# A change to a kernel

A Trainium2 kernel in raw Bass. Each change is traced through the code before it is run; then its result is given, and at the end why.

## The inputs

From the reference program:

~~~python
D_MODEL = 2048
BATCH = 1
SEQ = 256
DEPTH = 1
MIX_WIDTH = D_MODEL
GROUP_WIDTH = MIX_WIDTH // 4
HEAD_DIM = 128
N_HEADS_PER_MIXER = GROUP_WIDTH // HEAD_DIM
CHUNK = 128
SHORT_CONV = 3
CONFORMER_CONV = 31
POOL_WINDOWS = (2, 4, 8, 16)
POOL_GROUP = GROUP_WIDTH // len(POOL_WINDOWS)
D_FF = ((8 * D_MODEL // 3 + 255) // 256) * 256
PLE_DIM = 256
EPS = 1e-6
A_COLS = 2 * GROUP_WIDTH
B_COLS = 3 * GROUP_WIDTH
C_COLS = 2 * GROUP_WIDTH
D_COLS = GROUP_WIDTH
IN_COLS = A_COLS + B_COLS + C_COLS + D_COLS
N_MIXERS = 4
N_SWA = (DEPTH + 3) // N_MIXERS
N_RWKV = (DEPTH + 2) // N_MIXERS
N_MLSTM = (DEPTH + 1) // N_MIXERS
N_FOX = DEPTH // N_MIXERS
SWA_HEAD_DIM = 64
SWA_HEADS = D_MODEL // SWA_HEAD_DIM
SWA_KV_HEADS = SWA_HEADS // 8
SWA_GROUP = SWA_HEADS // SWA_KV_HEADS
SWA_WIDTH = SWA_HEADS * SWA_HEAD_DIM
SWA_KV_WIDTH = SWA_KV_HEADS * SWA_HEAD_DIM
SWA_IN = 2 * SWA_WIDTH + 2 * SWA_KV_WIDTH
SWA_WINDOW = 128
SWA_BLOCK = 128
REL_BUCKETS = 32
RWKV_N_MIX = 6
def setup_inputs(seed=0):
    out = dict(first_inputs(seed))
    for name, value in second_inputs(seed + 1).items():
        if name != "x":
            out[name + "_2"] = value
    return out
def setup_inputs(seed=0):
    import zlib
    import numpy as np
    out = dict(_drawn_inputs(seed))
    spreads = {}
    factors = {'sgu_ln_g': 5.931,
     'sgu_ln_b': 8.0,
     'sgu_b': 4.144,
     'cf_conv_b': 4.358,
     'cf_ln_g': 3.477,
     'cf_ln_b': 8.0,
     'norm_ple_g': 7.846,
     'rel_bias_2': 2.821,
     'swa_norm_2': 4.48,
     'swa_q_gain_2': 8.0,
     'swa_k_gain_2': 8.0,
     'swa_sinks_2': 32.509}
    for name, (base, spread) in spreads.items():
        noise = np.random.default_rng([zlib.crc32(name.encode()), seed]).standard_normal(out[name].shape)
        drawn = base * np.exp(spread * noise) if base else spread * noise
        out[name] = __import__('jax').numpy.asarray(drawn.astype(out[name].dtype))
    for name, factor in factors.items():
        out[name] = (out[name] * factor).astype(out[name].dtype)
    return out
~~~

## The kernel

This version passes the check below. Parts that the changes do not touch are left out, as marked.

~~~python
import numpy as np
from contextlib import ExitStack
import concourse.bass as bass
import concourse.mybir as mybir
F32 = mybir.dt.float32
F32R = mybir.dt.float32r
ALU = mybir.AluOpType
ACT = mybir.ActivationFunctionType
AX = mybir.AxisListType.X
P = 128
D = 2048
S = 256
T = S // P
CW = 512
NG = D // CW
KT = D // P
CK = 2
EPS = 1e-6
RAW = 8
SPL = 4
TAPS = 31
WINDOWS = (2, 4, 8, 16)
HD = 64
HG = 8
MASKED = -1e30
IN_ORDER = (6, 5, 2, 4, 3, 7, 1, 0)
U_G, U_A, U_H, U_CG, U_BG, U_D, U_V, U_U = range(8)
OUT_ROWS = (4, 6, 12, 14, 0, 2, 8, 10)
SWA_ORDER = (4, 0, 1, 2, 3, 5, 6, 7, 8)
UNITS = [(8, e) for e in "adadaaaa"]
UNITS += [(1, "a")] * 4
UNITS += [(8, "d")] * 4
FFN_UNIT = len(UNITS)
for _round in range(3):
    _pairs = 4 if _round < 2 else 3
    UNITS += [(8, "a"), (8, "d")] * _pairs
    UNITS += [(2 * _pairs, "d")] * 4
PLE_UNIT = len(UNITS)
UNITS += [(8, "a")] * 4
SWA_UNIT = len(UNITS)
UNITS += [(8, "a")] * 9
SO_UNIT = len(UNITS)
UNITS += [(8, "d")] * 4
START = [sum(n for n, _ in UNITS[:u]) for u in range(len(UNITS) + 1)]
PROJ_UNIT, OUT_UNIT = 8, 12
HALVES = "d" + "xx" * 4 + "d" + "dx" + "aa" + "aa" + "dd" + "aa" + "xx" + "dd" + "aa" + "xx"
H_MIX, H_X, H_VEC, H_INIT, H_HC, H_SC, H_BG, H_PZ, H_PO, H_CB, H_CN, H_OA = 0, 1, 9, 10, 12, 14, 16, 18, 20, 22, 24, 26
H_FFN = len(HALVES)
HALVES += "xx"
H_HID = len(HALVES)
HALVES += "xx" * 3
H_PLE = len(HALVES)
HALVES += "xx"
H_SWA = len(HALVES)
HALVES += "xx"
H_Q, H_PT, H_PV = {}, {}, {}
for _g in range(5):
    if _g == 0:
        H_Q[0] = len(HALVES)
        HALVES += "aa"
        continue
    q = _g - 1
    H_PT[q, 0] = len(HALVES); HALVES += "aa"
    H_PV[q, 0] = len(HALVES); HALVES += "d"
    H_PT[q, 1] = len(HALVES); HALVES += "aa"
    if _g < 4:
        H_Q[_g] = len(HALVES); HALVES += "aa"
    H_PV[q, 1] = len(HALVES); HALVES += "d"
    H_PT[q, 2] = len(HALVES); HALVES += "aa"
    H_PV[q, 2] = len(HALVES); HALVES += "d"
H_OG = len(HALVES)
HALVES += "xx"
T_FFN, T_HID, T_PLE, T_SWA, T_OG = 0, 3, 11, 14, 17
ROUNDS = ((0, 0, 8, 1), (1, 0, 4, 2), (1, 4, 4, 2))
BUSY = (35, 40, 47, 56, 57, 60, 61, 62, 63)
class Lap:
    def __init__(self, oct=0, a=0, d=0, h=0, turns=0):
        self.oct, self.a, self.d, self.h, self.turns = oct, a, d, h, turns
    @classmethod
    def at(cls, r, j=0):
        return cls(12 * r + 2 * j, 4 * r + j, 8 * r + j, 2 * r, 3 * r + j)
ONCE = Lap()
def bucket_rows():
    n = np.arange(3 * P)
    dist = n - (P - 1)
    valid = (dist >= 0) & (dist < P)
    dd = np.where(valid, dist, 0)
    exact = 16
    large = exact + (np.log(np.maximum(dd, 1).astype(np.float32) / exact) / np.log(P / exact)
                     * (32 - exact)).astype(np.int32)
    bucket = np.where(dd < exact, dd, np.minimum(large, 31))
    rows = np.zeros((33, 3 * P), np.float32)
    rows[bucket[valid], n[valid]] = 1.0
    rows[32, ~valid] = MASKED
    return rows
def pool_counts():
    return np.array([[min(t + 1, w) for w in WINDOWS for t in range(16)]], np.float32)
def build(nc, x, p, norm_mix_g, w_in, sgu_ln_g, sgu_ln_b, sgu_w, sgu_b, sc_conv_w, cf_conv_w,
          cf_conv_b, cf_ln_g, cf_ln_b, pool_w, pool_scale, w_out, norm_ffn_g, w_gate, w_up, w_down,
          norm_ple_g, w_ple_gate, w_ple_proj, final_norm_g, rel_bias, swa_norm, swa_w_in,
          swa_q_gain, swa_k_gain, swa_sinks, swa_w_out, buckets, counts, out, bias_rows):
    def rows(w):
        return w.rearrange("l (k p) n -> p (l k) n", p=P)
    win_v, wout_v, wg_v, wu_v, wd_v = map(rows, (w_in, w_out, w_gate, w_up, w_down))
    wpg_v, wpp_v, swi_v, swo_v = map(rows, (w_ple_gate, w_ple_proj, swa_w_in, swa_w_out))
    x_v = x.rearrange("b (t p) n -> p (b t) n", p=P)
    out_v = out.rearrange("b (t p) n -> p (b t) n", p=P)
    with ExitStack() as ctx:
        def sb(name, shape, dt=F32):
            return ctx.enter_context(nc.sbuf_tensor(name, shape, dt))
        def bank(name):
            return ctx.enter_context(nc.psum_tensor(name, [P, 512], F32))
        def sem(name):
            return ctx.enter_context(nc.semaphore(name))
        w_raw = sb("w_raw", [P, RAW, CK, CW])
        w_hi = sb("w_hi", [P, SPL, CK, CW], F32R)
        w_lo = sb("w_lo", [P, SPL, CK, CW], F32R)
        yh, yl = sb("yh", [P, KT, S], F32R), sb("yl", [P, KT, S], F32R)
        hh, hl = sb("hh", [P, KT, S], F32R), sb("hl", [P, KT, S], F32R)
        resid = sb("resid", [P, T, D])
        wide = sb("wide", [P, T, D])
        big = sb("big", [P, D])
        tile = [sb(f"tile{i}", [P, 1024]) for i in range(8)]
        def tok(i):
            return tile[i][:].rearrange("p (t n) -> p t n", t=T)
        def feat(i):
            return tile[i][:].rearrange("p (k n) -> p k n", k=4)
        ident = sb("ident", [P, P])
        vec = sb("vec", [P, 114])
        cw = sb("cw", [P, TAPS * 4])
        gfs = sb("gfs", [P, KT])
        gqk = sb("gqk", [P, 1])
        sinks = sb("sinks", [P, 32])
        rcount = sb("rcount", [P, 4, 16])
        first16 = sb("first16", [P, 4, 16])
        minus_half = sb("minus_half", [P, 16])
        ssq = sb("ssq", [P, 4, T, NG])
        ssq_x1 = sb("ssq_x1", [P, T])
        ms = sb("ms", [P, 12, 16])
        eps_ms = sb("eps_ms", [P, 12, 16])
        rs = sb("rs", [P, 12, 16])
        rr = sb("rr", [P, T])
        st = sb("st", [P, 8, 6])
        mv = sb("mv", [P, 8, 2])
        cst = sb("cst", [P, T, 6])
        cmv = sb("cmv", [P, T, 2])
        smx = sb("smx", [P, 12, 8])
        negm = sb("negm", [P, 12, 8])
        ssink = sb("ssink", [P, 12, 8])
        ssum = sb("ssum", [P, 12, 8])
        rden = sb("rden", [P, 12, 8])
        V_MIX, V_FFN, V_PLE, V_FIN, V_SWA = 0, 16, 32, 48, 64
        V_CB, V_LG, V_LB, V_SC, V_PS, V_SB, V_Q, V_K = 80, 84, 88, 92, 104, 108, 112, 113
        R_X, R_SGU, R_CONF, R_FFN, R_PLE, R_FIN, R_SWA, R_K, R_Q = range(9)
        acc = [[bank(f"acc{i}{t}") for t in range(T)] for i in range(2)]
        tp = [bank(f"tp{i}") for i in range(2)]
        sp = [bank(f"sp{i}") for i in range(2)]
        x_in = [sem(f"x_in{c}") for c in range(8)]
        mix_in = sem("mix_in")
# ... lines 160 to 193 left out
        expd = sem("expd")
        og_ready = sem("og_ready")
        last_bank = sem("last_bank")
        last_sums = sem("last_sums")
        turned = sem("turned")
        turned_hi = sem("turned_hi")
        turned_lo = sem("turned_lo")
        k_turned = sem("k_turned")
        stored = sem("stored")
        def wait_left(eng, u, lap=ONCE):
            e = UNITS[u][1]
            n = sum(1 for _, o in UNITS[:u + 1] if o == e)
            eng.wait_ge(left[e], n + (lap.a if e == "a" else lap.d))
        def wait_unit(eng, u, lap=ONCE):
            eng.wait_ge(used, START[u + 1] + 8 * lap.oct)
        def taker(h):
            return "a" if HALVES[h] == "a" else "d"
        def wait_half_left(eng, h, lap=ONCE):
            n = sum(1 for i in range(h + 1) if taker(i) == taker(h))
            eng.wait_ge(tp_left[taker(h)], n + (lap.h if taker(h) == "d" else 0))
        def wait_half(eng, h, lap=ONCE):
            eng.wait_ge(tp_ready, h + 1 + lap.h)
        def hi_count(h):
            return sum(1 for i in range(h + 1) if HALVES[i] == "x")
        def bank_of(h):
            return (sp if h in (H_X + 2, H_X + 3, H_X + 6, H_X + 7) else tp)[h % 2]
        def before(h):
            if h in (H_MIX, H_X, H_X + 2, H_X + 3):
                return None
            return h - 4 if H_X + 4 <= h <= H_X + 9 else h - 2
        def half_tile(h):
            return bank_of(h)[:].rearrange("p (k n) -> p k n", k=2)
# ... lines 226 to 246 left out
        TURN = 3
        def conv_operands(lag, f):
            col = 4 * (TAPS - 1 - lag) + f
            return feat(0)[:, f, 0:S - lag], cw[:, col:col + 1], vec[:, V_CB + f:V_CB + f + 1]
# ... lines 251 to 253 left out
            def load(s, view, k, col, lap=ONCE):
                if s >= RAW:
                    sp_.wait_ge(lo_ready, s - RAW + 1 + 8 * lap.oct)
                sp_.dma_start(w_raw[:, s % RAW], view[:, bass.ds(k, CK), bass.ds(col, CW)]).then_inc(
                    raw_in[s % RAW], 16)
# ... lines 259 to 272 left out
            def load_pair(s, col, lap=ONCE):
                for c in range(8):
                    load(s + c, wg_v, CK * c, col, lap)
                for c in range(8):
                    load(s + 8 + c, wu_v, CK * c, col, lap)
# ... lines 278 to 324 left out
            def rsqrt(k, src, n, scale):
                pool.wait_ge(want, k + 1)
                pool.tensor_scalar(eps_ms[:, k, 0:n], src, scale, EPS, ALU.mult, ALU.add).then_inc(eps_done, 1)
                pool.wait_ge(eps_done, k + 1)
                pool.tensor_tensor(rs[:, k, 0:n], eps_ms[:, k, 0:n], minus_half[:, 0:n], ALU.pow).then_inc(got, 1)
# ... lines 330 to 339 left out
            def load_bias(g):
                src = bass.AP(bias_rows.tensor, g * HG * 3 * P, [[1, P], [3 * P, HG], [1, 2 * P]])
                pool.dma_start(big[:].rearrange("p (h n) -> p h n", h=HG), src).then_inc(bias_in, 16)
# ... lines 343 to 354 left out
        def _(act):
            def split(s, lap=ONCE):
                act.wait_ge(raw_in[s % RAW], 16 * (s // RAW + 1) + 16 * lap.oct)
                if s >= SPL:
                    act.wait_ge(used, s - SPL + 1 + 8 * lap.oct)
                act.activation(w_hi[:, s % SPL], w_raw[:, s % RAW], ACT.Copy).then_inc(hi_ready, 1)
            def take(u, dst, func, scale, lap=ONCE):
                wait_unit(act, u, lap)
                for t in range(T):
                    s_ = scale if isinstance(scale, float) else scale[:, t:t + 1]
                    last = act.activation(dst[:, t], acc[u % 2][t][:], func, scale=s_)
                last.then_inc(left["a"], 1)
            def high(h, dst, gains=None, lap=ONCE, halves=2):
                for i in range(halves):
                    wait_half(act, h + i, lap)
                    if gains is None:
                        last = act.activation(dst[:, 2 * i:2 * i + 2], half_tile(h + i), ACT.Copy)
                    else:
                        for k in range(2):
                            last = act.activation(dst[:, 2 * i + k], half_tile(h + i)[:, k], ACT.Copy,
                                                  scale=gains[:, 2 * i + k:2 * i + k + 1])
                    last.then_inc(feat_hi, 1)
            def turned_high(n, dst, gains=None, lap=ONCE, turned_in=TURN):
                act.wait_ge(turned, n + 1 + lap.turns)
                if gains is None:
                    last = act.activation(dst, feat(turned_in), ACT.Copy)
                else:
                    for k in range(4):
                        last = act.activation(dst[:, k], feat(TURN)[:, k], ACT.Copy, scale=gains[:, k:k + 1])
                last.then_inc(turned_hi, 1)
            def ffn_turned_high(j):
                turned_high(T_FFN + j, yh[:, 4 * j:4 * j + 4], vec[:, V_FFN + 4 * j:V_FFN + 4 * j + 4])
            def ple_turned_high(j):
                turned_high(T_PLE + j, yh[:, 4 * j:4 * j + 4], vec[:, V_PLE + 4 * j:V_PLE + 4 * j + 4])
            def swa_turned_high(j):
                turned_high(T_SWA + j, hh[:, 4 * j:4 * j + 4], gfs[:, 4 * j:4 * j + 4])
            def copy(h, dst, scale=1.0):
                for i in range(2):
                    wait_half(act, h + i)
                    act.activation(dst[:, 512 * i:512 * (i + 1)], tp[(h + i) % 2][:], ACT.Copy,
                                   scale=scale).then_inc(tp_left["a"], 1)
            def square(row, j, junk=6):
                if row or j:
                    act.wait_ge(squares, 8 * row + 2 * j)
                for t in range(T):
                    act.activation(tok(junk)[:, t], resid[:, t, CW * j:CW * (j + 1)], ACT.Square,
                                   accum_out=ssq[:, row, t, j:j + 1]).then_inc(squares, 1)
# ... lines 402 to 405 left out
            for u in range(8):
                for c in range(8):
# ... lines 408 to 443 left out
                    if (u, c) == (7, 5):
                        high(H_PO, hh[:, 4:8], vec[:, V_PS:V_PS + 4])
            wide_v = wide[:]
            for j in range(4):
                split(START[PROJ_UNIT + j])
# ... lines 449 to 477 left out
            def pair(s, u, lap, kt=None, first=False, fresh=False):
                for c in range(16):
# ... lines 480 to 489 left out
                    if c == 11:
                        if first:
                            act.wait_ge(got, R_FFN + 1)
                        else:
                            wait_left(act, u - 1, lap)
                        take(u, tok(0), ACT.Silu, rf, lap)
            pair(START[FFN_UNIT], FFN_UNIT, ONCE, first=True)
            with act.Fori(0, 2) as r:
                with act.Fori(0, 3) as j:
                    pair(START[FFN_UNIT + 2], FFN_UNIT + 2, Lap.at(r, j), kt=j * 4)
                for d in range(4):
                    for c in range(8):
                        split(START[FFN_UNIT + 8 + d] + c, Lap.at(r))
                        if (d, c) == (0, 5):
                            high(H_HID, hh[:, 12:16], None, Lap.at(r))
                pair(START[FFN_UNIT + 12], FFN_UNIT + 12, Lap.at(r))
            base = FFN_UNIT + 26
            with act.Fori(0, 2) as j:
                lap = Lap(2 * j, j, j, 0, j)
                for c in range(16):
                    split(START[base] + c, lap)
                    if c == 9:
                        turned_high(T_HID + 6, hh[:, bass.ds(j * 4, 4)], None, lap)
                    if c == 11:
                        wait_left(act, base - 1, lap)
                        take(base, tok(0), ACT.Silu, rf, lap)
            for d in range(4):
                for c in range(6):
                    split(START[base + 4 + d] + c)
                    if (d, c) == (0, 5):
                        high(H_HID + 4, hh[:, 8:12])
                    if d and c == 4:
                        wait_left(act, base + 4 + d - 1)
                        square(2, d - 1)
                    if d >= 2 and c == 1:
                        ple_turned_high(d - 2)
            rp = rs[:, R_PLE]
            for j in range(NG):
                for c in range(8):
                    split(START[PLE_UNIT + j] + c)
                    if (j, c) == (0, 1):
                        ple_turned_high(2)
                    if j == 0 and c == 4:
                        wait_left(act, PLE_UNIT - 1)
                        square(2, 3)
                    if j == 0 and c == 5:
                        high(H_PLE, yh[:, 12:16], vec[:, V_PLE + 12:V_PLE + 16])
                    if j and c == 3:
                        if j == 1:
                            act.wait_ge(got, R_PLE + 1)
                        else:
                            act.wait_ge(x1_ready, j - 1)
                        take(PLE_UNIT + j - 1, tok(0), ACT.Sigmoid, rp)
                    if j and c == 4:
                        act.wait_ge(x1_ready, j)
                        square(3, j - 1)
                    if j >= 2 and c == 1:
                        swa_turned_high(j - 2)
            def exp(g, r):
                n = 3 * g + r
                _, h0, nh, nk = ROUNDS[r]
                act.wait_ge(smax, n + 1)
                sv = tile[(2, 6)[n % 2]][:].rearrange("p (h n) -> p h n", h=nh)
                for i in range(nh):
                    act.activation(sv[:, i], sv[:, i], ACT.Exp, bias=negm[:, n, i:i + 1],
                                   accum_out=ssum[:, n, i:i + 1])
                act.activation(ssink[:, n, 0:nh], ssink[:, n, 0:nh], ACT.Exp).then_inc(expd, 1)
            for v in range(9):
                for c in range(8):
                    split(START[SWA_UNIT + v] + c)
                    if (v, c) == (0, 1):
                        swa_turned_high(2)
                    if (v, c) == (0, 3):
                        act.wait_ge(x1_ready, 3)
                        take(PLE_UNIT + 3, tok(0), ACT.Sigmoid, rp)
                    if (v, c) == (0, 4):
                        act.wait_ge(x1_ready, 4)
                        square(3, 3)
                    if (v, c) == (0, 5):
                        high(H_SWA, hh[:, 12:16], gfs[:, 12:16])
                    if (v, c) in ((0, 7), (1, 0)):
                        t = v
                        act.wait_ge(x1_ready, 5)
                        act.activation(wide[:, t], resid[:, t], ACT.Square,
                                       accum_out=ssq_x1[:, t:t + 1]).then_inc(squares, 1)
                    if (v, c) == (1, 3):
                        act.wait_ge(prod, 2)
                        take(SWA_UNIT, tok(0), ACT.Copy, rr)
                    if c == 0 and 3 <= v <= 6:
                        copy(H_Q[v - 3], tile[4], gqk[:, 0:1])
                    if c == 1 and v >= 7:
                        turned_high(T_OG + v - 7, yh[:, 4 * (v - 7):4 * (v - 7) + 4], turned_in=5)
                    if c == 2 and 4 <= v <= 7:
                        copy(H_PT[v - 4, 2], tile[7])
                    if c == 2 and 3 <= v <= 6:
                        exp(v - 3, 0)
                    if c == 3 and 2 <= v <= 5:
                        take(SWA_UNIT + v - 1, tok(1), ACT.Copy, rr)
                    if c == 3 and v >= 6:
                        if v > 6:
                            act.wait_ge(og_ready, v - 6)
                        take(SWA_UNIT + v - 1, tok(1), ACT.Silu, rr)
                    if c == 4 and 3 <= v <= 6:
                        exp(v - 3, 1)
                    if c == 5 and 3 <= v <= 6:
                        copy(H_PT[v - 3, 0], tile[7])
                    if c == 6 and 3 <= v <= 6:
                        exp(v - 3, 2)
                    if c == 7 and 3 <= v <= 6:
                        copy(H_PT[v - 3, 1], tile[7])
            for j in range(NG):
                for c in range(8):
                    split(START[SO_UNIT + j] + c)
                    if (j, c) == (0, 1):
                        turned_high(T_OG + 2, yh[:, 8:12], turned_in=5)
                    if (j, c) == (0, 3):
                        act.wait_ge(og_ready, 3)
                        take(SO_UNIT - 1, tok(1), ACT.Silu, rr)
                    if (j, c) == (0, 5):
                        high(H_OG, yh[:, 12:16])
        @block.vector
        def _(dve):
            steps = [0]
            def step(ins):
                steps[0] += 1
                ins.then_inc(vstep, 1)
                dve.wait_ge(vstep, steps[0])
            def split(s, lap=ONCE):
                dve.wait_ge(hi_ready, s + 1 + 8 * lap.oct)
                dve.tensor_tensor(w_lo[:, s % SPL], w_raw[:, s % RAW], w_hi[:, s % SPL].bitcast(F32),
                                  ALU.subtract).then_inc(lo_ready, 1)
            def low(h, dst, hi, gains=None, lap=ONCE, halves=2):
                for i in range(halves):
                    dve.wait_ge(feat_hi, hi_count(h + i) + lap.h)
                    if gains is None:
                        last = dve.tensor_tensor(dst[:, 2 * i:2 * i + 2], half_tile(h + i),
                                                 hi[:, 2 * i:2 * i + 2].bitcast(F32), ALU.subtract)
                    else:
                        for k in range(2):
                            f = 2 * i + k
                            last = dve.scalar_tensor_tensor(dst[:, f], half_tile(h + i)[:, k], gains[:, f:f + 1],
                                                            hi[:, f].bitcast(F32), ALU.mult, ALU.subtract)
                    last.then_inc(tp_left["d"], 1)
            def turn(src, quarters, done=None, turn_in=TURN):
                for q in quarters:
                    for r in range(4):
                        block = src[P // 4 * q:P // 4 * (q + 1)].rearrange("p t (k r n) -> p t k r n", k=4, r=4)[:, :, :, r]
                        into = feat(turn_in)[P // 4 * r:P // 4 * (r + 1)].rearrange(
                            "p k (t q n) -> p t k q n", t=T, q=4)[:, :, :, q]
                        last = dve.transpose(into, block)
                if done is not None:
                    last.then_inc(done, 1)
            def turned_low(n, dst, hi, gains=None, lap=ONCE, turned_in=TURN):
                dve.wait_ge(turned_hi, n + 1 + lap.turns)
                if gains is None:
                    last = dve.tensor_tensor(dst, feat(turned_in), hi.bitcast(F32), ALU.subtract)
                else:
                    for k in range(4):
                        last = dve.scalar_tensor_tensor(dst[:, k], feat(TURN)[:, k], gains[:, k:k + 1],
                                                        hi[:, k].bitcast(F32), ALU.mult, ALU.subtract)
                last.then_inc(turned_lo, 1)
            def ffn_turned_low(j):
                q = slice(4 * j, 4 * j + 4)
                turned_low(T_FFN + j, yl[:, q], yh[:, q], vec[:, V_FFN + 4 * j:V_FFN + 4 * j + 4])
            def ple_turned_low(j):
                q = slice(4 * j, 4 * j + 4)
                turned_low(T_PLE + j, yl[:, q], yh[:, q], vec[:, V_PLE + 4 * j:V_PLE + 4 * j + 4])
            def swa_turned_low(j):
                q = slice(4 * j, 4 * j + 4)
                turned_low(T_SWA + j, hl[:, q], hh[:, q], gfs[:, q])
            def add_resid(u, j, lap=ONCE):
                wait_unit(dve, u, lap)
                for t in range(T):
                    cols = resid[:, t, CW * j:CW * (j + 1)]
                    last = dve.tensor_tensor(cols, acc[u % 2][t][:], cols, ALU.add)
                last.then_inc(left["d"], 1)
            def request(k, count):
                dve.wait_ge(squares, count)
                dve.tensor_reduce(ms[:, k, 0:T], ssq[:, {R_X: 0, R_FFN: 1, R_PLE: 2, R_FIN: 3}[k]], AX,
                                  ALU.add).then_inc(want, 1)
# ... lines 670 to 672 left out
            def conv_steps(lag):
                for f in range(4):
                    dst, (src, w_, bias) = feat(1)[:, f, lag:S], conv_operands(lag, f)
                    if lag == 0:
                        dve.tensor_scalar(dst, src, w_, bias, ALU.mult, ALU.add).then_inc(conv, 1)
                    else:
                        dve.wait_ge(conv, 4 * (lag - 1) + f + 1)
                        dve.scalar_tensor_tensor(dst, src, w_, dst, ALU.mult, ALU.add).then_inc(conv, 1)
            for u in range(8):
                for c in range(8):
# ... lines 683 to 727 left out
                    if (u, c) == (5, 0):
                        wait_half_left(dve, H_SC + 1)
                        for lag in range(3):
                            for f in range(4):
                                col = V_SC + 4 * (2 - lag) + f
                                src, dst = feat(4)[:, f, 0:S - lag], feat(5)[:, f, lag:S]
                                if lag == 0:
                                    last = dve.tensor_scalar(dst, src, vec[:, col:col + 1], None, ALU.mult)
                                else:
                                    last = dve.scalar_tensor_tensor(dst, src, vec[:, col:col + 1], dst, ALU.mult, ALU.add)
                            step(last)
# ... lines 739 to 802 left out
            for j in range(NG):
                for c in range(8):
# ... lines 805 to 822 left out
                    if j and c >= 4:
                        if c == 4:
                            wait_left(dve, OUT_UNIT + j - 1)
                        turn(resid[:, :, CW * (j - 1):CW * j], (c - 4,), turned if c == 7 else None)
                    if j >= 2 and c == 1:
                        ffn_turned_low(j - 2)
            rf = rs[:, R_FFN]
            def hidden(u, lap=ONCE):
                wait_left(dve, u, lap)
                wait_unit(dve, u + 1, lap)
                for t in range(T):
                    last = dve.scalar_tensor_tensor(tok(1)[:, t], acc[(u + 1) % 2][t][:], rf[:, t:t + 1],
                                                    tok(0)[:, t], ALU.mult, ALU.mult)
                last.then_inc(left["d"], 1)
            def pair(s, u, lap, before, n=None, kt=None, first=False):
                for c in range(16):
# ... lines 839 to 846 left out
                    if kt is not None and 5 <= c <= 8:
                        if c == 5:
                            wait_left(dve, u - 1, lap)
                        turn(tok(1), (c - 5,), turned if c == 8 else None)
                    if kt is not None and c == 9:
                        turned_low(n, hl[:, bass.ds(kt, 4)], hh[:, bass.ds(kt, 4)], None, lap)
# ... lines 853 to 872 left out
            for d in range(4):
                for c in range(6):
# ... lines 875 to 881 left out
                    if d and c >= 3:
                        if c == 3:
                            wait_left(dve, base + 4 + d - 1)
                        turn(resid[:, :, CW * (d - 1):CW * d], (c - 3,))
                    if d >= 2 and c == 0:
                        turn(resid[:, :, CW * (d - 2):CW * (d - 1)], (3,), turned)
                    if d >= 2 and c == 1:
                        ple_turned_low(d - 2)
            def add_gated(j):
                wait_left(dve, PLE_UNIT + j)
                step(dve.tensor_tensor(tok(0), tok(0), wide[:, :, CW * j:CW * (j + 1)], ALU.mult))
                cols = resid[:, :, CW * j:CW * (j + 1)]
                dve.tensor_tensor(cols, cols, tok(0), ALU.add).then_inc(x1_ready, 1)
            for j in range(NG):
                for c in range(8):
                    split(START[PLE_UNIT + j] + c)
                    if (j, c) == (0, 0):
                        turn(resid[:, :, 2 * CW:3 * CW], (3,), turned)
                    if (j, c) == (0, 1):
                        ple_turned_low(2)
# ... lines 902 to 908 left out
                    if j and c >= 4:
                        if c == 4:
                            dve.wait_ge(x1_ready, j)
                        turn(resid[:, :, CW * (j - 1):CW * j], (c - 4,), turned if c == 7 else None)
                    if j >= 2 and c == 1:
                        swa_turned_low(j - 2)
            def query_stats(g):
                dve.wait_ge(q_squares, g + 1)
                dve.tensor_reduce(ms[:, R_Q + g, :], tile[5][:].rearrange("p (h n) -> p h n", n=HD), AX,
                                  ALU.add).then_inc(want, 1)
            def softmax_max(g, r):
                n = 3 * g + r
                t, h0, nh, nk = ROUNDS[r]
                dve.wait_ge(scores, n + 1)
                if r == 0:
                    dve.wait_ge(got, R_Q + g + 1)
                    dve.wait_ge(bias_in, 16 * (g + 2))
                w = P * nk
                sv = tile[(2, 6)[n % 2]][:].rearrange("p (h n) -> p h n", h=nh)
                bias = big[:].rearrange("p (h n) -> p h n", h=HG)
                for i in range(nh):
                    src = sp[i % 2][:, w * (i // 2):w * (i // 2) + w]
                    h = h0 + i
                    last = dve.scalar_tensor_tensor(sv[:, i], src, rs[:, R_Q + g, 8 * t + h:8 * t + h + 1],
                                                    bias[:, h, 0:w][:, ::-1], ALU.mult, ALU.add)
                last.then_inc(scored, 1)
                dve.wait_ge(scored, n + 1)
                step(dve.tensor_reduce(smx[:, n, 0:nh], sv, AX, ALU.max))
                snk = sinks[:, HG * g + h0:HG * g + h0 + nh]
                step(dve.tensor_tensor(smx[:, n, 0:nh], smx[:, n, 0:nh], snk, ALU.max))
                dve.tensor_scalar(negm[:, n, 0:nh], smx[:, n, 0:nh], -1.0, None, ALU.mult)
                dve.tensor_tensor(ssink[:, n, 0:nh], snk, smx[:, n, 0:nh], ALU.subtract).then_inc(smax, 1)
            def weighted(g, r):
                n = 3 * g + r
                t, h0, nh, nk = ROUNDS[r]
                dve.wait_ge(expd, n + 1)
                step(dve.tensor_tensor(rden[:, n, 0:nh], ssum[:, n, 0:nh], ssink[:, n, 0:nh], ALU.add))
                step(dve.reciprocal(rden[:, n, 0:nh], rden[:, n, 0:nh]))
                h = H_PV[g, r]
                wait_half(dve, h)
                dst = wide[:, t, CW * g + HD * h0:CW * g + HD * (h0 + nh)].rearrange("p (h n) -> p h n", n=HD)
                src = tp[h % 2][:, 0:HD * nh].rearrange("p (h n) -> p h n", n=HD)
                by = rden[:, n, 0:nh].unsqueeze(2).to_broadcast([P, nh, HD])
                dve.tensor_tensor(dst, src, by, ALU.mult).then_inc(tp_left["d"], 1)
            def gated(g):
                wait_left(dve, SWA_UNIT + 5 + g)
                cols = wide[:, :, CW * g:CW * (g + 1)]
                if g == 3:
                    wait_half_left(dve, H_PV[3, 2])
                dve.tensor_tensor(cols, cols, tok(1), ALU.mult).then_inc(og_ready, 1)
            for v in range(9):
                for c in range(8):
                    split(START[SWA_UNIT + v] + c)
                    if (v, c) == (0, 1):
                        swa_turned_low(2)
                    if (v, c) == (0, 3):
                        add_gated(3)
                    if (v, c) == (0, 5):
                        low(H_SWA, hl[:, 12:16], hh[:, 12:16], gfs[:, 12:16])
                        request(R_FIN, 32)
                    if (v, c) == (0, 6):
                        dve.wait_ge(got, R_FIN + 1)
                        dve.wait_ge(bias_in, 16)
                        for t in range(T):
                            last = dve.scalar_tensor_tensor(resid[:, t], resid[:, t], rs[:, R_FIN, t:t + 1], big[:],
                                                            ALU.mult, ALU.mult)
                        last.then_inc(x1_ready, 1)
                    if (v, c) == (1, 1):
                        dve.wait_ge(squares, 34)
                        dve.engine_nop().then_inc(want, 1)
                    if (v, c) == (1, 2):
                        dve.wait_ge(got, R_SWA + 1)
                        dve.tensor_tensor(rr[:], rs[:, R_FIN, 0:T], rs[:, R_SWA, 0:T], ALU.mult).then_inc(prod, 1)
                    if (v, c) == (2, 0):
                        wait_left(dve, SWA_UNIT)
                        kv = tok(0)[:, :, 0:256]
                        step(dve.tensor_tensor(tok(5)[:, :, 0:256], kv, kv, ALU.mult))
                        for t in range(T):
                            last = dve.tensor_reduce(ms[:, R_K, 4 * t:4 * t + 4],
                                                     tok(5)[:, t, 0:256].rearrange("p (h n) -> p h n", n=HD), AX, ALU.add)
                        last.then_inc(want, 1)
                    if (v, c) == (2, 1):
                        dve.wait_ge(got, R_K + 1)
                        for t in range(T):
                            k_ = tok(0)[:, t, 0:256].rearrange("p (h n) -> p h n", n=HD)
                            by = rs[:, R_K, 4 * t:4 * t + 4].unsqueeze(2).to_broadcast([P, 4, HD])
                            kd = tok(2)[:, t].rearrange("p (h d n) -> p h d n", h=4, d=2)
                            for d in range(2):
                                last = dve.tensor_tensor(kd[:, :, d], k_, by, ALU.mult)
                        step(last)
                    if v == 2 and 2 <= c <= 5:
                        turn(tok(2), (c - 2,), k_turned if c == 5 else None, turn_in=3)
                    if c == 1 and v >= 7:
                        q = slice(4 * (v - 7), 4 * (v - 7) + 4)
                        turned_low(T_OG + v - 7, yl[:, q], yh[:, q], turned_in=5)
                    if c == 1 and 4 <= v <= 7:
                        weighted(v - 4, 1)
                    if c == 1 and 3 <= v <= 6:
                        softmax_max(v - 3, 0)
                    if c == 3 and 3 <= v <= 6:
                        softmax_max(v - 3, 1)
                    if c == 3 and 4 <= v <= 7:
                        weighted(v - 4, 2)
                    if c == 7 and 2 <= v <= 5:
                        query_stats(v - 2)
                    if c == 3 and v >= 6:
                        gated(v - 6)
                    if c >= 4 and v >= 6:
                        if c == 4:
                            dve.wait_ge(og_ready, v - 5)
                        turn(wide[:, :, CW * (v - 6):CW * (v - 5)], (c - 4,), turned if c == 7 else None, turn_in=5)
                    if c == 5 and 3 <= v <= 6:
                        softmax_max(v - 3, 2)
                    if c == 6 and 3 <= v <= 6:
                        weighted(v - 3, 0)
            for j in range(NG):
                for c in range(8):
                    split(START[SO_UNIT + j] + c)
                    if (j, c) == (0, 1):
                        turned_low(T_OG + 2, yl[:, 8:12], yh[:, 8:12], turned_in=5)
                    if (j, c) == (0, 3):
                        gated(3)
                    if (j, c) == (0, 5):
                        low(H_OG, yl[:, 12:16], yh[:, 12:16])
                    if j and c == 3:
                        add_resid(SO_UNIT + j - 1, j - 1)
            for t in range(T):
                dve.wait_ge(last_bank, t + 1)
                cols = resid[:, t, 3 * CW:]
                dve.tensor_tensor(cols, acc[(SO_UNIT + 3) % 2][t][:], cols, ALU.add).then_inc(last_sums, 1)
        @block.tensor
        def _(pe):
            def chunk(s, u, c, xh, xl, lap=ONCE, by_bank=None):
                if c == 0 and u >= 2:
                    wait_left(pe, u - 2, lap)
                pe.wait_ge(lo_ready, s + 1 + 8 * lap.oct)
                n = UNITS[u][0]
                for t in range(T):
                    for k in range(CK):
                        f = CK * c + k
                        dst, tk = acc[u % 2][t][:], slice(P * t, P * (t + 1))
                        pe.matmul(dst, xh[:, f, tk], w_lo[:, s % SPL, k], start=(f == 0), stop=False)
                        pe.matmul(dst, xh[:, f, tk], w_hi[:, s % SPL, k], start=False, stop=False)
                        last = pe.matmul(dst, xl[:, f, tk], w_hi[:, s % SPL, k], start=False,
                                         stop=(f == CK * n - 1))
                    if by_bank is not None:
                        last.then_inc(by_bank, 1)
                if by_bank is None:
                    last.then_inc(used, 1)
            def free(h, lap=ONCE):
                if before(h) is not None:
                    wait_half_left(pe, before(h), lap)
            def to_features(h, src, lap=ONCE):
                for i in range(2):
                    free(h + i, lap)
                    for k in range(2):
                        for t in range(T):
                            f = 2 * i + k
                            last = pe.transpose(half_tile(h + i)[:, k, P * t:P * (t + 1)],
                                                src[:, t, P * f:P * (f + 1)], ident[:])
                    last.then_inc(tp_ready, 1)
            def blocks(h, src, n=8):
                for b in range(n):
                    i = b // 4
                    if b % 4 == 0:
                        free(h + i)
                    last = pe.transpose(tp[(h + i) % 2][:, P * (b % 4):P * (b % 4 + 1)], src(b), ident[:])
                    if b % 4 == 3:
                        last.then_inc(tp_ready, 1)
            def keep_busy(n):
                for _ in range(n):
                    pe.matmul(acc[1][0][:, 0:P], ident[:], ident[:], start=True, stop=True)
            pe.wait_ge(consts, 3)
            keep_busy(5)
            pe.wait_ge(mix_in, 16)
            pe.transpose(tp[H_MIX % 2][:, 0:KT], tile[0][0:KT, 0:P], ident[0:KT, 0:KT]).then_inc(tp_ready, 1)
            def turn_x(c):
                pe.wait_ge(x_in[c], 16)
                free(H_X + c)
                for k in range(2):
                    for t in range(T):
                        f = CK * c + k
                        last = pe.transpose(half_tile(H_X + c)[:, k, P * t:P * (t + 1)],
                                            resid[:, t, P * f:P * (f + 1)], ident[:])
                last.then_inc(tp_ready, 1)
            def first_chunk(c):
                def products(xs, ws, start, stop):
                    for t in range(T):
                        for k in range(CK):
                            f = CK * c + k
                            last = pe.matmul(acc[0][t][:], xs[:, f, P * t:P * (t + 1)], ws[:, c % SPL, k],
                                             start=start and f == 0, stop=stop and f == KT - 1)
                    return last
                pe.wait_ge(feat_hi, hi_count(H_X + c))
                pe.wait_ge(hi_ready, c + 1)
                products(yh, w_hi, True, False)
# ... lines 1105 to 1112 left out
            for u in range(8):
                for c in range(8):
                    if u == 0:
                        first_chunk(c)
                    else:
                        chunk(START[u] + c, u, c, yh, yl)
                    if (u, c) == (1, 0):
# ... lines 1120 to 1187 left out
            def pair(s, u, lap, first=False):
                for c in range(16):
                    if first and c in (0, 2, 4):
                        pe.wait_ge(turned_lo, T_FFN + c // 2 + 1)
                    if first and c == 6:
                        wait_half_left(pe, H_FFN + 1)
                    chunk(s + c, u + c // 8, c % 8, yh, yl, lap)
                    if first and c == 2:
                        wait_left(pe, OUT_UNIT + 3)
                        to_features(H_FFN, resid[:, :, 3 * CW:])
            pair(START[FFN_UNIT], FFN_UNIT, ONCE, first=True)
            with pe.Fori(0, 2) as r:
# ... lines 1200 to 1202 left out
                for d in range(4):
                    for c in range(8):
                        if (d, c) == (0, 0):
                            pe.wait_ge(turned_lo, T_HID + 3 + lap.turns)
                        if (d, c) == (0, 6):
                            wait_half_left(pe, H_HID + 1, lap)
# ... lines 1209 to 1216 left out
            for d in range(4):
                for c in range(6):
                    u = base + 4 + d
                    if (d, c) == (0, 0):
                        pe.wait_ge(turned_lo, T_HID + 8)
                    if (d, c) == (0, 4):
                        wait_half_left(pe, H_HID + 5)
# ... lines 1224 to 1227 left out
            for j in range(NG):
                for c in range(8):
                    u = PLE_UNIT + j
                    if j == 0 and c in (0, 2, 4):
                        pe.wait_ge(turned_lo, T_PLE + c // 2 + 1)
                    if (j, c) == (0, 6):
                        wait_half_left(pe, H_PLE + 1)
# ... lines 1235 to 1238 left out
            def score(g, r):
# ... lines 1240 to 1254 left out
                last.then_inc(scores, 1)
            def turn(g, r):
                n = 3 * g + r
                pe.wait_ge(expd, n + 1)
                blocks(H_PT[g, r], lambda b: tile[(2, 6)[n % 2]][:, P * b:P * (b + 1)])
            def weigh(g, r):
                t, h0, nh, nk = ROUNDS[r]
                wait_half_left(pe, H_PT[g, r] + 1)
                h = H_PV[g, r]
                free(h)
                for i in range(nh):
                    for k in range(nk):
                        last = pe.matmul(tp[h % 2][:, HD * i:HD * (i + 1)], tile[7][:, P * (nk * i + k):P * (nk * i + k + 1)],
                                         tok(0)[:, k, 256 + HD * g:256 + HD * (g + 1)], start=(k == 0), stop=(k == nk - 1))
                last.then_inc(tp_ready, 1)
            for v in range(9):
                for c in range(8):
                    u = SWA_UNIT + v
                    if v == 0 and c in (0, 2, 4):
                        pe.wait_ge(turned_lo, T_SWA + c // 2 + 1)
                    if (v, c) == (0, 6):
                        wait_half_left(pe, H_SWA + 1)
# ... lines 1277 to 1284 left out
                    if c == 2 and 3 <= v <= 6:
                        turn(v - 3, 0)
                        score(v - 3, 2)
                    if c == 3 and 3 <= v <= 6:
                        weigh(v - 3, 0)
                    if c == 4 and 3 <= v <= 6:
                        turn(v - 3, 1)
                    if c == 5 and 2 <= v <= 5:
                        wait_left(pe, u - 1)
# ... lines 1294 to 1298 left out
                    if c == 7 and 3 <= v <= 6:
                        turn(v - 3, 2)
            for j in range(NG):
                for c in range(8):
                    u = SO_UNIT + j
                    if j == 0 and c in (0, 2, 4):
                        pe.wait_ge(turned_lo, T_OG + c // 2 + 1)
                    if (j, c) == (0, 6):
                        wait_half_left(pe, H_OG + 1)
                    chunk(START[u] + c, u, c, yh, yl, by_bank=last_bank if (j, c) == (NG - 1, 7) else None)
                    if (j, c) == (0, 3):
                        pe.wait_ge(og_ready, 4)
                        to_features(H_OG, wide[:, :, 3 * CW:])
_INS = ["x", "p", "norm_mix_g", "w_in", "sgu_ln_g", "sgu_ln_b", "sgu_w", "sgu_b", "sc_conv_w", "cf_conv_w",
        "cf_conv_b", "cf_ln_g", "cf_ln_b", "pool_w", "pool_scale", "w_out", "norm_ffn_g", "w_gate", "w_up",
        "w_down", "norm_ple_g", "w_ple_gate", "w_ple_proj", "final_norm_g", "rel_bias_2", "swa_norm_2",
        "swa_w_in_2", "swa_q_gain_2", "swa_k_gain_2", "swa_sinks_2", "swa_w_out_2"]
def kernel(**inputs):
# ... lines 1317 to 1322 left out
    for name in _INS:
        a = _np.ascontiguousarray(inputs[name])
        arrays[f"in_{name}"] = a
        args.append(nc.dram_tensor(f"in_{name}", a.shape, _mybir.dt.from_np(a.dtype), kind="ExternalInput").ap())
    for name, a in (("buckets", bucket_rows()), ("counts", pool_counts())):
        arrays[f"const_{name}"] = a
        args.append(nc.dram_tensor(f"const_{name}", a.shape, _mybir.dt.float32, kind="ExternalInput").ap())
    out = nc.dram_tensor("out", (1, S, D), _mybir.dt.float32, kind="ExternalOutput").ap()
    bias_rows = nc.dram_tensor("bias_rows", (32, 3 * P), _mybir.dt.float32, kind="Internal").ap()
# ... lines 1332 to 1335 left out
~~~

## The check

Each version is built for the chip and then run in the instruction-level simulator with its race detector on. The run must end, and the outputs must be finite and agree with the reference within bounds. A version can fail by a data race, a semaphore race, a deadlock, NaN or inf, wrong values, a read of memory that it has not written, or a refusal by the build. The simulator fills memory that was never written with NaN and refuses most reads of bytes that still belong to an earlier tile.

## Change 1, to the kernel above

~~~diff
--- before.py
+++ after.py
@@ -71,6 +71,7 @@
 H_OG = len(HALVES)
 HALVES += "xx"
 T_FFN, T_HID, T_PLE, T_SWA, T_OG = 0, 3, 11, 14, 17
+OG_TURNS = [(7, 2), (7, 3), (7, 4), (7, 5), (7, 7), (8, 0), (8, 1), (8, 2), (8, 4), (8, 5), (8, 6), (8, 7)]
 ROUNDS = ((0, 0, 8, 1), (1, 0, 4, 2), (1, 4, 4, 2))
 BUSY = (35, 40, 47, 56, 57, 60, 61, 62, 63)
 class Lap:
@@ -577,7 +578,7 @@
                         take(SWA_UNIT, tok(0), ACT.Copy, rr)
                     if c == 0 and 3 <= v <= 6:
                         copy(H_Q[v - 3], tile[4], gqk[:, 0:1])
-                    if c == 1 and v >= 7:
+                    if (v, c) in ((7, 6), (8, 3)):
                         turned_high(T_OG + v - 7, yh[:, 4 * (v - 7):4 * (v - 7) + 4], turned_in=5)
                     if c == 2 and 4 <= v <= 7:
                         copy(H_PT[v - 4, 2], tile[7])
@@ -998,7 +999,7 @@
                         step(last)
                     if v == 2 and 2 <= c <= 5:
                         turn(tok(2), (c - 2,), k_turned if c == 5 else None, turn_in=3)
-                    if c == 1 and v >= 7:
+                    if (v, c) in ((7, 6), (8, 3)):
                         q = slice(4 * (v - 7), 4 * (v - 7) + 4)
                         turned_low(T_OG + v - 7, yl[:, q], yh[:, q], turned_in=5)
                     if c == 1 and 4 <= v <= 7:
@@ -1013,10 +1014,12 @@
                         query_stats(v - 2)
                     if c == 3 and v >= 6:
                         gated(v - 6)
-                    if c >= 4 and v >= 6:
-                        if c == 4:
-                            dve.wait_ge(og_ready, v - 5)
-                        turn(wide[:, :, CW * (v - 6):CW * (v - 5)], (c - 4,), turned if c == 7 else None, turn_in=5)
+                    if (v, c) in OG_TURNS:
+                        g, q = divmod(OG_TURNS.index((v, c)), 4)
+                        if q == 0:
+                            dve.wait_ge(og_ready, g + 1)
+                            dve.wait_ge(turned_lo, T_OG + g)
+                        turn(wide[:, :, CW * g:CW * (g + 1)], (q,), turned if q == 3 else None, turn_in=5)
                     if c == 5 and 3 <= v <= 6:
                         softmax_max(v - 3, 2)
                     if c == 6 and 3 <= v <= 6:
~~~

### Trace

1. The hunks, in order.
   - Hunk 1 adds the module constant `OG_TURNS`, twelve (v, c) pairs.
   - Hunk 2 (ScalarE) moves `turned_high(T_OG + v - 7, ...)` from (7,1) and (8,1) to (7,6) and (8,3). It touches tile5, yh and semaphores `turned` and `turned_hi`.
   - Hunk 3 (VectorE) moves the matching `turned_low` to the same points. It touches tile5, yh, yl, `turned_hi` and `turned_lo`.
   - Hunk 4 (VectorE) places the twelve quarter turns by `OG_TURNS` instead of c = 4..7 of v = 6..8, and adds a wait on `turned_lo`. It touches wide, tile5, `og_ready` and `turned`.

2. Index arithmetic, by hand. `divmod(index, 4)` gives g=0 at (7,2),(7,3),(7,4),(7,5); g=1 at (7,7),(8,0),(8,1),(8,2); g=2 at (8,4) to (8,7). Each group has q = 0,1,2,3 once, and `turned` is raised only at q=3: at (7,5), (8,2) and (8,7). The third `turned_high` stays in the SO loop at (0,1). The high/low pairs at (7,6) and (8,3) use `T_OG + v - 7` = 17 and 18, with yh columns 0:4 and 4:8. Group and consumer agree. The locals `g` and `q` shadow nothing used freely: `gated`, `weighted` and `softmax_max` take `g` as a parameter, and `turned_low` is given `q` as a slice before the reassignment at any later c.

3. Is the new `dve.wait_ge(turned_lo, T_OG + g)` satisfiable? `turned_lo` is raised once per turning: FFN 3, HID 8, PLE 3, SWA 3, which matches T_OG = 17. At (7,2) it needs 17, and the SWA low with n=16 was issued at (0,1). At (7,7) it needs 18, raised by the low at (7,6). At (8,4) it needs 19, raised by the low at (8,3). Each increment precedes its wait in VectorE program order, so none can block on its own future.

4. Can `og_ready` block? `gated(0)`, `gated(1)` and `gated(2)` sit at (6,3), (7,3) and (8,3). The turns start at (7,2) needing 1, at (7,7) needing 2 and at (8,4) needing 3. Each is preceded in program order. Since `gated` carries the increment itself, its write of wide has finished before the transposes read it. The Trainium skill warns that the drain does not make a same-engine read-after-write safe without a semaphore; here the semaphore exists.

5. Could tile5 be overwritten while the earlier group is still read? Readers of group 0 are ScalarE at (7,6) and VectorE at (7,6). The low waits `turned_hi` >= 18, so ScalarE has finished, and the g=1 turn waits `turned_lo` >= 18, so VectorE's own read has finished too. Group 1 is read at (8,3), and g=2 starts at (8,4) behind `turned_lo` >= 19. The low at (8,3) in turn waited `turned_hi` >= 19. Closed for both.

6. Earlier tenants of tile5: the last printed one is the query squares for g=3, read by `query_stats(3)` at (5,7) after `q_squares` >= 4. The first turn used to be at (6,4) and is now at (7,2). Its `og_ready` >= 1 wait covers a VectorE instruction issued after that reduction. The key turning uses tile3 (`turn_in=3`), not tile5.

7. Does wide keep its data longer than before? Group 0 columns 0:512 must stay until (7,5), group 1 columns until (8,2). Writers in this span are `weighted(3, 0)` at (6,6), `weighted(3, 1)` at (7,1) and `weighted(3, 2)` at (7,3), all in columns 1536:2048, then `gated(1)` in 512:1024; `gated(2)` in 1024:1536 comes after (8,2). The g=0 turns at (7,3) to (7,5) read columns 0:512 only. The g=1 turns at (8,0) to (8,2) precede `gated(2)`, and its columns differ anyway. No overlap.

8. Deadlock around the moved ScalarE wait at (7,6).
   - ScalarE needs `turned` >= 18, from VectorE (7,5). VectorE before that needs ScalarE's hi splits up to (7,5), the take of SWA_UNIT+6 at ScalarE (7,3) for `gated(1)`, and PE's half H_PV[3,2] for `weighted(3,2)`.
   - That half needs `copy(H_PT[3,2], tile[7])` at ScalarE (7,2). All of this lies before (7,6) on ScalarE.
   - ScalarE's take at (7,3) waits `og_ready` >= 1, raised at VectorE (6,3).
   - No cycle: VectorE at (7,6) then waits `turned_hi` >= 18, which ScalarE raises at (7,6).

9. The same at (8,3), where three things meet. ScalarE order is split, `turned_high(18)`, then the take, which waits `og_ready` >= 2. VectorE order is split, `turned_low(18)`, then `gated(2)`, which waits for that take. `turned` >= 19 comes from VectorE (8,2), before either. `turned_high` releases the low, and the take releases `gated(2)`. The orders agree. If the take came first the count would also be met, so nothing hinges on it.

10. Weight-ring pressure: ScalarE's split at step s needs `used` of s-3, so ScalarE may be up to four chunks ahead of PE. PE chunk c needs `lo_ready` from VectorE's split of c, which stands first in each c body, before the moved waits. A stall at (7,6) or (8,3) therefore does not withhold a chunk that the stalled event needs.

11. Consumers. PE at SO c=0 waits `turned_lo` >= 18 (raised at (7,6)), c=2 waits 19 (at (8,3)), and c=4 waits 20 (VectorE SO (0,1)). VectorE SO (0,1) needs `turned_hi` 20, from ScalarE SO (0,1) after `turned` 20 at (8,7). None depends on PE's c=4 chunk: ScalarE's split at SO (0,1) needs only PE's (8,5). PE's acc wait at SO c=0 needs SWA_UNIT+7 taken, which happens at ScalarE (8,3). Fine.

12. Did the removed waits order something else?
   - ScalarE (7,1) no longer waits `turned`. The next ScalarE work is `copy(H_PT[3,2], tile[7])` at (7,2), guarded by `wait_half`; by the HALVES order that half follows H_PV[3,1], the PE product that reads the old tile7. The take into tile1 at (7,3) has its own `og_ready` >= 1.
   - VectorE (6,4) no longer waits `og_ready`. `softmax_max(3,2)` at (6,5) has `scores`, and `weighted(3,0)` at (6,6) has `expd` and `wait_half`.
   - `gated(1)` and `gated(2)` read wide columns written by `weighted` one or two units earlier. Later `step` waits, such as those in `weighted(3,1)` at (7,1), follow those writes on VectorE's strict FIFO, so they have completed.

13. yh and yl columns 0:8 are now written later within the SWA units. The printed SWA turnings target hh/hl. The SWA chunk line itself is left out. The PLE readers of yh finished long before, by the `used` waits of ScalarE's splits, and the later write only lengthens that margin. Legality is unchanged: the same transposes with the same views and one input each.

14. Weighing: no fault found. The riskiest new access is the g=1 turn's write into tile5 at (7,7), directly after `turned_low(17)` at (7,6). It is closed by `dve.wait_ge(turned_lo, T_OG + g)` together with the low's wait on `turned_hi`. The left-out PE lines are not altered by the diff. The forecast is a pass.

Verdict before the run: it passes the check (chance of passing: 93 in 100).

### Result

The version passed the check. It also gave the right result on a Trainium2 chip.

## Why change 1 passed

A near version failed with a data race:

~~~text
RaceCondition: Single-core race (core 0)
WRITE(tile5) without proper synchronization with prior op READ(tile5) which is DVE instruction #1293, but this WRITE is only synchronized with DVE instructions through #1291.
Prior Instruction I-5079 : DVE TensorTensor wait:S[turned_hi]>=18 out=[dt.float32r@yl_set:[[4096, 128], [1, 1024]]] in=[dt.float32@tile5_set:[[1024, 128], [1, 1024]], dt.float32@yh_set:[[4096, 128], [1, 1024]]] op=AluOpType.subtract  update:S[turned_lo]++1
Current Instruction I-5083 : DVE StreamTranspose wait:S[og_ready]>=2 out=[dt.float32@tile5_set:[[1024, 32], [128, 2], [256, 4], [1, 32]]] in=[dt.float32@wide_set+512:[[4096, 32], [2048, 2], [128, 4], [1, 32]]] 
~~~

From that version to this one:

~~~diff
--- before.py
+++ after.py
@@ -1019,4 +1019,5 @@
                         if q == 0:
                             dve.wait_ge(og_ready, g + 1)
+                            dve.wait_ge(turned_lo, T_OG + g)
                         turn(wide[:, :, CW * g:CW * (g + 1)], (q,), turned if q == 3 else None, turn_in=5)
                     if c == 5 and 3 <= v <= 6:
~~~

The tightest place is tile5 between consecutive groups. `turned_low` for group 0 reads all of tile5 on VectorE at (7,6), and the first quarter turn of group 1 overwrites part of it at (7,7), on the same engine. Issue order alone does not show completion there: the message counts the write as synchronized only through DVE instruction #1291, while the read is #1293.

The line that orders the pair is `dve.wait_ge(turned_lo, T_OG + g)`. The read itself raises `turned_lo`; with g=1 the wait needs 18, which is that increment. At (8,4) g=2 needs 19, raised by the low at (8,3).

The near version lacked only this line. Its message names exactly the pair: I-5079, the TensorTensor that reads tile5 and updates `turned_lo`, and I-5083, the StreamTranspose into tile5 that waits only on `og_ready` >= 2. That count comes from `gated(1)` at (7,3), ahead of the read, so it says nothing about it.

Before the change a group's low at (7,1) or (8,1) and the next group's first turn at c=4 were separated by `gated` at c=3 and the wait on its `og_ready` at c=4, an increment issued after the read. Moving group 0's low past `gated(1)`, to (7,6), removed that cover for the g=1 turn; at (8,3) the low still stands before `gated(2)`, whose awaited `og_ready` covers it at (8,4).

The rule is from the message; the VectorE page likewise warns that DRAIN is not a data-visibility fence.

The trace in hindsight. The forecast was right. Step 5 decided it: it asked whether "VectorE's own read has finished too" and closed it with `turned_lo` >= 18, the wait the near version lacked.

Step 12 miscounts in "one or two units earlier": `weighted(1, r)` runs at (4,6), (5,1) and (5,3) and `gated(1)` at (7,3), so the distance is two or three units, and the same holds for g=2. Its conclusion stands on the `step` waits it names, not on FIFO order alone: each awaits an increment of a VectorE instruction issued after those writes.

Steps 8 to 11 leaned in part on PE lines that are left out; the run settles that no deadlock arises there.

To carry over. When a reader of a scratch tile is moved past an instruction whose awaited increment used to cover it, check that the next VectorE write of that tile stands behind a wait, directly or through a chain of other engines' waits, on an increment raised by the reader itself or by a later compute instruction or explicit drain of the reader's engine, or, for a VectorE reader, that an explicit drain stands between the two.
